# A change to a kernel

A Trainium2 kernel in raw Bass. Each change is traced through the code before it is run; then its result is given, and at the end why.

## The inputs

From the reference program:

~~~python
D_MODEL = 1024
BATCH = 1
SEQ = 512
DEPTH = 1
DEC_BATCH = 8
DEC_SEQ = 16
PAST_LEN = 1024
CHUNK = 64
CONV_W = 4
LRU_WIDTH = 1024
LRU_HEADS = 8
LRU_BLOCK = LRU_WIDTH // LRU_HEADS
LRU_C = 8.0
D_INNER = 2 * D_MODEL
SSD_HEAD_DIM = 64
SSD_HEADS = D_INNER // SSD_HEAD_DIM
SSD_GROUPS = 4
HEADS_PER_GROUP = SSD_HEADS // SSD_GROUPS
D_STATE = 128
SSD_CONV_DIM = D_INNER + 2 * SSD_GROUPS * D_STATE
N_BRANCH = 2
FFN_DIM = 2816
EPS = 1e-6
IN_COLS = 2 * LRU_WIDTH + D_INNER + SSD_CONV_DIM + SSD_HEADS + N_BRANCH * D_MODEL
kernel_name = 'hybrid_rglru_ssd_macaron_stream_step'
~~~

The reference program's inputs, by name, type and shape:

~~~text
x_prompt: float32 [1, 512, 1024]
x_sample: float32 [8, 16, 1024]
state_lru_conv: float32 [1, 8, 3, 1024]
state_lru_h: float32 [1, 8, 1024]
state_ssd_conv: float32 [1, 8, 3, 3072]
state_ssd_h: float32 [1, 8, 32, 64, 128]
norm_ffn1_g: float32 [1, 1024]
ffn1_w_up: float32 [1, 1024, 5632]
ffn1_w_down: float32 [1, 2816, 1024]
norm_mix_g: float32 [1, 1024]
w_in: float32 [1, 1024, 9248]
b_gate: float32 [1, 2048]
lru_conv_w: float32 [1, 4, 1024]
lru_conv_b: float32 [1, 1024]
lru_w_rg: float32 [1, 8, 128, 128]
lru_b_rg: float32 [1, 1024]
lru_w_ig: float32 [1, 8, 128, 128]
lru_b_ig: float32 [1, 1024]
lru_lambda: float32 [1, 1024]
ssd_conv_w: float32 [1, 4, 3072]
ssd_conv_b: float32 [1, 3072]
ssd_dt_bias: float32 [1, 32]
ssd_A_log: float32 [1, 32]
ssd_D: float32 [1, 32]
ssd_norm_g: float32 [1, 2048]
w_br_lru: float32 [1, 1024, 1024]
w_br_ssd: float32 [1, 2048, 1024]
w_out: float32 [1, 1024, 1024]
norm_ffn2_g: float32 [1, 1024]
ffn2_w_up: float32 [1, 1024, 5632]
ffn2_w_down: float32 [1, 2816, 1024]
norm_final_g: float32 [1024]
~~~

## The kernel

This version passes the check below. Parts that the changes do not touch are left out, as marked.

~~~python
from contextlib import ExitStack
import concourse.bass as bass
from concourse import mybir
F32 = mybir.dt.float32
F32R = mybir.dt.float32r
ACT = mybir.ActivationFunctionType
ALU = mybir.AluOpType
P = 128
D_MODEL = 1024
SEQ, DEC_B, DEC_L = 512, 8, 16
TOK = SEQ + DEC_B * DEC_L
HALF = TOK // 2
KT = D_MODEL // P
NT = TOK // P
FFN = 2816
FFN_GROUPS = [8, 8, 6]
HEADS, HD, NS = 32, 64, 128
GROUPS, HPG = 4, 8
PAIRS = HPG // 2
D_INNER = 2048
CONV_TILES = KT + 24
COL_GATE, COL_Z, COL_XBC, COL_DT, COL_MIX = 1024, 2048, 4096, 7168, 7200
HIST = 3
EXT_P = HIST + SEQ
EXT = EXT_P + DEC_B * (HIST + DEC_L)
TAIL = HIST * (1 + DEC_B)
EPS = 1e-6
TINY = 1e-30
GELU_C, GELU_A = 0.7978845608028654, 0.044715
UP_UNITS = [2 * n for n in FFN_GROUPS]
FFN_UNITS = sum(UP_UNITS) + 8 * len(FFN_GROUPS)
PRE_OUTS = 2 + 2 * NT
U_FFN1, O_FFN1 = 0, PRE_OUTS
U_LRU, O_LRU = U_FFN1 + FFN_UNITS, O_FFN1 + FFN_UNITS
U_DT, O_DT = U_LRU + 2 * KT, O_LRU + 2 * KT
GRP_UNITS, GRP_OUTS = 18, 30
UG_Z, UG_MIX, UG_BR = 6, 10, 14
OG_Z = 6
OG_MIX = (10, 15, 20, 21)
OG_OLD, OG_NEW = (11, 16), (13, 18)
OG_BR = 22
U_GRP, O_GRP = U_DT + 1, O_DT + 1
U_MRG, O_MRG = U_GRP + GROUPS * GRP_UNITS, O_GRP + GROUPS * GRP_OUTS
U_OUT, O_OUT = U_MRG + KT, O_MRG + KT
O_TAIL = O_OUT + KT
TAIL_OUTS = 5
U_FFN2, O_FFN2 = U_OUT + KT, O_TAIL + TAIL_OUTS
U_END, O_FIN = U_FFN2 + FFN_UNITS, O_FFN2 + FFN_UNITS
V_SCW, V_SCB, V_LCB = 0, 96, 120
V_LCW, V_BR, V_BI, V_LAM, V_NF1, V_NMIX, V_NF2, V_SNG, V_BG = (128 + x for x in (0, 32, 40, 48, 56, 64, 72, 80, 96))
V_SET1 = 112
def norm_index(kind):
    return {"ffn1": 0, "mix": 1, "grp": 2, "ffn2": 2 + GROUPS}[kind]
SQ_FFN1, SQ_MIX, SQ_GRP, SQ_FFN2 = 0, KT, 2 * KT, 2 * KT + GROUPS * PAIRS
LV_P, LV_Q, LV_LA, LV_IX, LV_V, LV_U0, LV_AH, LV_U1, LV_A0, LV_SCAN, LV_Y = range(1, 12)
LV = 11
LA_G2, LA_TR, LA_TI, LA_TG, LA_A, LA_T2, LA_A2, LA_SQ = range(1, 9)
LA = 8
SA_BT, SA_L, SA_ES = 1, 2, 3
SA = 3
SV_CBM, SV_XD, SV_XDD, SV_G, SV_T1, SV_T2, SV_Y, SV_H0, SV_H1 = range(1, 10)
SV, SV_GRP = 9, 4 * 9 + 7
SP_XT, SP_CB, SP_SEG, SP_YD, SP_E, SP_YO, SP_ST = range(1, 8)
SP, SP_GRP = 7, 4 * 7 + 6
DT_V, DT_A = 16, 8
N_PARAMS, N_CONST = 17, 18
SEMAPHORES = """const xin0 xin1 xin2 xin3 xin4 params w_in0 w_in1 w_hi_done w_lo_done out_ready out_free
sq_done sq_summed rs_act rs_step xn_done xh_done xl_done ff_th ff_hi ff_lo start_v start_a
hist_in ext_in conv tail_in wg_in gates_mm lru_v lru_a htail_in spill e_out eg_in
dt_v dt_a dt_p gtr xb_th xb_out z_th z_out eq_mm eq_cp m_built ht_zero ssd_p ssd_a ssd_v bseq
h0_in hs_step hs_out hp_mm hp_cp hp_out yz acc_zero gate_th gate_out gate_in0 gate_in1 mg_b mg_v yl_hi_done yl_lo_done
mh_done ml_done reload tails_out gfin fin_a fin_v y_dma""".split()
def feature_tile(buf, i):
    return buf[:, bass.ds(i, 1), :].rearrange("p o n -> p (o n)")
def halves(ap):
    return ap.rearrange("p (h c) -> p h c", h=2)
def sampled(ap):
    return ap.rearrange("p (b c) -> p b c", b=DEC_B)
def layer(nc, x_prompt, x_sample, state_lru_conv, state_lru_h, state_ssd_conv, state_ssd_h,
# ... lines 80 to 86 left out
    with ctx:
        def sb(stack, name, shape, dt=F32):
            return stack.enter_context(nc.sbuf_tensor(name, shape, dt))
        s = {n: ctx.enter_context(nc.semaphore(n)) for n in SEMAPHORES}
        resid = sb(ctx, "resid", [P, KT, TOK])
        act_hi = sb(ctx, "act_hi", [P, KT, TOK], F32R)
        act_lo = sb(ctx, "act_lo", [P, KT, TOK], F32R)
# ... lines 94 to 97 left out
        ones = sb(ctx, "ones", [P, P])
# ... lines 99 to 111 left out
        squares = sb(ctx, "squares", [P, 2, TOK])
        rstd = sb(ctx, "rstd", [P, TOK])
        rtmp = sb(ctx, "rtmp", [P, TOK])
        rvar = sb(ctx, "rvar", [P, TOK])
# ... lines 116 to 127 left out
            tail_rows = sb(sc, "tail_rows", [TAIL, CONV_TILES * P])
            htail_rows = sb(sc, "htail_rows", [1 + DEC_B, D_MODEL])
# ... lines 130 to 133 left out
        mix = ExitStack()
# ... lines 135 to 161 left out
        eq = sb(mix, "eq", [P, PAIRS * (DEC_B + 1)])
        xf = sb(mix, "xf", [P, PAIRS + 2, TOK])
# ... lines 164 to 178 left out
        y_t = squares[:, 0, 0:512].rearrange("p (q l) -> p q l", q=PAIRS)
# ... lines 180 to 183 left out
        pu = [ctx.enter_context(nc.psum_tensor(f"pu{i}", [P, 2, 512], F32)) for i in range(2)]
        pn = [ctx.enter_context(nc.psum_tensor(f"pn{i}", [P, 2, 512], F32)) for i in range(2)]
        x_spill = nc.dram_tensor("x_spill", [P, KT * TOK], F32, kind="Internal").ap()
        e_spill = nc.dram_tensor("e_spill", [HEADS, TOK], F32, kind="Internal").ap()
        gate_spill = nc.dram_tensor("gate_spill", [KT, P, 2 * TOK], F32, kind="Internal").ap()
        gate_buf = (rtmp[:, :], ext[:, HIST:HIST + TOK], ext[:, HIST:HIST + TOK], rtmp[:, :])
        def v(col, n=1):
            return vec[:, bass.ds(col, n)]
        def out(o):
            return pu[o % 2][:, :, 0:HALF]
        FFNS = ((U_FFN1, O_FFN1, 0, ffn1_w_up[0], ffn1_w_down[0]),
                (U_FFN2, O_FFN2, 22, ffn2_w_up[0], ffn2_w_down[0]))
        W_IN = w_in[0]
# ... lines 197 to 199 left out
        def ffn_plan(u, o, ci):
            for gi, n in enumerate(FFN_GROUPS):
                yield gi, n, u, o, ci, u + 2 * n, o + 2 * n
                u, o, ci = u + 2 * n + KT, o + 2 * n + KT, ci + n
# ... lines 204 to 206 left out
            def load(k, base, per, i, src, nk=KT, wide=False):
                side = (base + k) % 2
                if not (isinstance(i, int) and base + per * i + k < 2):
                    sp.wait_ge(s["w_lo_done"], per * i + (base + k - 1))
                dst = w_raw[:, side, 0:nk, :]
                if wide:
                    dst = w_raw[:, side, :, :].rearrange("p (k two) c -> p k (two c)", two=2)
                sp.dma_start(dst, src).then_inc(s[f"w_in{side}"], 16)
            def cols(w, c, k0=0, nk=KT, width=P):
                return w[k0 * P:(k0 + nk) * P, bass.ds(c, width)].rearrange("(k p) c -> p k c", p=P)
# ... lines 217 to 272 left out
        def _(pool):
            steps = [0]
            def chain(ins):
                steps[0] += 1
                ins.then_inc(s["const"], 1)
                pool.wait_ge(s["const"], steps[0])
# ... lines 279 to 306 left out
            def history(n, c):
                pool.wait_ge(s["conv"], n * 7 + 1)
                dst = ext[:, EXT_P:EXT].rearrange("p (b c) -> p b c", b=DEC_B)[:, :, 0:HIST]
                src = hist[:, bass.ds(c, 1), :].rearrange("p o (b w) -> p (o b) w", b=DEC_B)
                pool.tensor_copy(dst, src).then_inc(s["hist_in"], 1)
            def last_rows(n, c):
                pool.wait_ge(s["ext_in"], n * 3 + 3)
                dst = tail[:, bass.ds(c, 1), :].rearrange("p o w -> p (o w)")
                pool.tensor_copy(dst[:, 0:HIST], ext[:, SEQ:EXT_P]).then_inc(s["tail_in"], 1)
                src = ext[:, EXT_P:EXT].rearrange("p (b c) -> p b c", b=DEC_B)[:, :, DEC_L:DEC_L + HIST]
                pool.tensor_copy(dst[:, HIST:TAIL].rearrange("p (b w) -> p b w", b=DEC_B), src).then_inc(s["tail_in"], 1)
                pool.wait_ge(s["tail_in"], n * 2 + 2)
# ... lines 319 to 338 left out
                def load_state(qq):
                    for a in range(2):
                        pool.dma_start(h0[:, a, :, :], h_src[bass.ds(g * PAIRS + (2 * qq + a), 1)].rearrange(
                            "o r b n -> r (o b) n")).then_inc(s["h0_in"], 16)
# ... lines 343 to 364 left out
                pool.wait_ge(s["hs_out"], g * 64 + 64)
                pool.wait_ge(s["hp_out"], g * 16 + 16)
                pool.wait_ge(s["gate_out"], g * 64 + 48)
            pool.wait_ge(s["out_free"], O_OUT)
            pool.dma_start(x_res[:, :, :].rearrange("p k t -> p (k t)"), x_spill).then_inc(s["reload"], 16)
            pool.wait_ge(s["out_free"], O_TAIL + TAIL_OUTS)
            pool.dma_start(lru_conv_p[0, 0], tail_rows[0:HIST, 0:D_MODEL]).then_inc(s["tails_out"], 16)
            pool.dma_start(ssd_conv_p[0, 0], tail_rows[0:HIST, D_MODEL:]).then_inc(s["tails_out"], 16)
            pool.dma_start(lru_conv_s[0].rearrange("b w c -> (b w) c"), tail_rows[HIST:TAIL, 0:D_MODEL]).then_inc(s["tails_out"], 16)
            pool.dma_start(ssd_conv_s[0].rearrange("b w c -> (b w) c"), tail_rows[HIST:TAIL, D_MODEL:]).then_inc(s["tails_out"], 16)
# ... lines 375 to 380 left out
        def _(pe):
            def open_out(o):
                if not (isinstance(o, int) and o < 2):
                    pe.wait_ge(s["out_free"], o - 1)
            def products(dst, side, tiles, hi, lo, ready=None):
                n, at, ins = 3 * len(tiles), 0, None
                for k, c in tiles:
                    if ready:
                        ready(k)
                    for w, a in ((w_hi, hi), (w_hi, lo), (w_lo, hi)):
                        for h in range(2):
                            ins = pe.matmul(dst[:, h, :], w[:, side, c, :], a[:, k, h * HALF:(h + 1) * HALF],
                                            start=(at == 0), stop=(at == n - 1))
                        at += 1
                ins.then_inc(s["out_ready"], 1)
            def unit(ub, ob, per_u, per_o, i, hi, lo, nk=KT, ready=None):
                pe.wait_ge(s["w_lo_done"], i * per_u + (ub + 1))
                open_out(i * per_o + ob)
                products(out(ob), ub % 2, [(t, t) for t in range(nk)], hi, lo, ready)
            def norm_sum(sq0, count):
                for k in range(count):
                    pe.wait_ge(s["sq_done"], sq0 + (k + 1))
                    for h in range(2):
                        ins = pe.matmul(pn[0][:, h, 0:HALF], ones[:, :],
                                        squares[:, k % 2, h * HALF:(h + 1) * HALF],
                                        start=(k == 0), stop=(k == count - 1))
                    ins.then_inc(s["sq_summed"], 1)
            def ffn(u, o, ci, sq0):
                norm_sum(sq0, KT)
                def cut(k):
                    pe.wait_ge(s["xl_done"], sq0 + (k + 1))
                for gi, n, uu, ou, cc, ud, od in ffn_plan(u, o, ci):
                    with pe.Fori(0, n) as i:
                        for k in range(2):
                            unit(uu + k, ou + k, 2, 2, i, act_hi, act_lo,
                                 ready=cut if gi == 0 and k == 0 else None)
                    def hidden(k):
                        if k >= n - 2:
                            pe.wait_ge(s["ff_lo"], cc + (k + 1))
                    with pe.Fori(0, KT // 2) as i:
                        for k in range(2):
                            unit(ud + k, od + k, 2, 2, i, h_hi, h_lo, n, ready=hidden if k == 0 else None)
# ... lines 423 to 440 left out
            for c in range(KT):
                ins = pe.transpose(pu[1][:, 1, c * DEC_B:(c + 1) * DEC_B], h0_rows[:, c * P:(c + 1) * P],
                                   ident[0:DEC_B, 0:DEC_B])
            ins.then_inc(s["out_ready"], 1)
            ffn(U_FFN1, O_FFN1, 0, SQ_FFN1)
            norm_sum(SQ_MIX, KT)
            with pe.Fori(0, KT) as j:
                for k in range(2):
                    unit(U_LRU + k, O_LRU + k, 2, 2, j, act_hi, act_lo,
                         ready=(lambda t: pe.wait_ge(s["xl_done"], SQ_MIX + t + 1)) if k == 0 else None)
                pe.wait_ge(s["wg_in"], j * 32 + 32)
                pe.wait_ge(s["conv"], j * 7 + 8)
# ... lines 453 to 472 left out
            with pe.Fori(0, GROUPS) as g:
                def grp_unit(k, nk=KT):
                    unit(U_GRP + k, O_GRP + k, GRP_UNITS, GRP_OUTS, g, act_hi, act_lo)
                def sv(t, step):
                    pe.wait_ge(s["ssd_v"], g * SV_GRP + (SV * t + step))
                def scores(t):
                    tile = slice(t * P, (t + 1) * P)
                    if t == 0:
                        pe.wait_ge(s["xb_out"], g * 6 + 6)
                    else:
                        sv(t - 1, SV_Y)
                    for q in range(PAIRS):
                        ins = pe.transpose(pn[0][:, 0, q * P:(q + 1) * P], xf[:, q, tile], ident[:, :])
                    ins.then_inc(s["ssd_p"], 1)
# ... lines 487 to 502 left out
                def inner(t):
                    sv(t, SV_G)
                    for h in range(HPG):
                        r = HD * (h % 2)
                        ins = pe.matmul(pn[0][r:r + HD, 0, (h // 2) * P:(h // 2 + 1) * P], xd[:, h, :], lmat[:, h, :],
                                        start=True, stop=True)
                    ins.then_inc(s["ssd_p"], 1)
                    for q in range(PAIRS):
                        ins = pe.matmul(pn[1][:, 0, q * P:(q + 1) * P], sel[:, q, :], e_g[:, t * P:(t + 1) * P],
                                        start=True, stop=True)
                    ins.then_inc(s["ssd_p"], 1)
                def gate_unit(f):
                    unit(U_GRP + UG_MIX + f, O_GRP + OG_MIX[f], GRP_UNITS, GRP_OUTS, g, act_hi, act_lo)
# ... lines 516 to 550 left out
                for qq in range(2):
# ... lines 552 to 567 left out
                    for a in range(2):
# ... lines 569 to 571 left out
                        for b in range(2):
                            ins = pe.matmul(pu[o % 2][:, b, :], xdd[:, 2 * q:2 * q + 2, :].rearrange("p h d -> p (h d)"),
                                            b_seq[:, 4 * b:4 * b + 4, :].rearrange("p b n -> p (b n)"),
                                            start=True, stop=True)
                        ins.then_inc(s["out_ready"], 1)
                    gate_unit(1 + qq)
                norm_sum(g * PAIRS + SQ_GRP, PAIRS)
                gate_unit(3)
                for r in range(4):
                    pe.wait_ge(s["w_lo_done"], g * GRP_UNITS + (U_GRP + UG_BR + r + 1))
# ... lines 582 to 587 left out
            with pe.Fori(0, KT // 2) as i:
                for m in range(2):
                    unit(U_MRG + m, O_MRG + m, 2, 2, i, yl_hi, yl_lo,
                         ready=(lambda t: pe.wait_ge(s["yl_lo_done"], t + 1)) if m == 0 else None)
            with pe.Fori(0, KT // 2) as i:
                for k in range(2):
                    unit(U_OUT + k, O_OUT + k, 2, 2, i, act_hi, act_lo,
                         ready=(lambda t: pe.wait_ge(s["ml_done"], t + 1)) if k == 0 else None)
            for a in range(4):
                o = O_TAIL + a
                open_out(o)
# ... lines 599 to 603 left out
            for b in range(KT):
                ins = pe.transpose(pu[o % 2][0:1 + DEC_B, b // 4, (b % 4) * P:(b % 4 + 1) * P], h_tail[:, b, :], ident[:, :])
            ins.then_inc(s["out_ready"], 1)
            ffn(U_FFN2, O_FFN2, 22, SQ_FFN2)
            pe.wait_ge(s["out_free"], O_FIN)
            for t in range(NT):
                o = O_FIN + t
# ... lines 611 to 615 left out
        def _(act):
            def cut_weights(u, per, i):
                side = u % 2
                act.wait_ge(s[f"w_in{side}"], i * (8 * per) + 16 * (u // 2 + 1))
                act.activation(w_hi[:, side, :, :], w_raw[:, side, :, :], ACT.Copy).then_inc(s["w_hi_done"], 1)
            def take(u, o, per_u, per_o, i, ahead=True):
                act.wait_ge(s["out_ready"], i * per_o + (o + 1))
                if ahead:
                    cut_weights(u + 2, per_u, i)
            def norm(n, sq0, src, count, scale, ready):
                for k in range(count):
                    ready(k)
                    if k >= 2:
                        act.wait_ge(s["sq_summed"], sq0 + (k - 1))
                    act.activation(squares[:, k % 2, :], src[:, k, :], ACT.Square).then_inc(s["sq_done"], 1)
                act.wait_ge(s["sq_summed"], sq0 + count)
                act.activation(halves(rtmp[:, :]), pn[0][:, :, 0:HALF], ACT.Ln, scale=scale,
                               bias=eps_col[:, 0:1]).then_inc(s["rs_act"], 1)
                act.wait_ge(s["rs_act"], n * 2 + 1)
                act.activation(rstd[:, :], rtmp[:, :], ACT.Exp, scale=-0.5).then_inc(s["rs_act"], 1)
            def norm_cut(sq0, count, hi):
                for k in range(count):
                    act.wait_ge(s["xn_done"], sq0 + (k + 1))
                    act.activation(hi[:, k, :], squares[:, k % 2, :], ACT.Copy).then_inc(s["xh_done"], 1)
            def ffn(u, o, ci, n_norm, sq0, final):
                norm(n_norm, sq0, resid, KT, 1.0 / D_MODEL, lambda k: act.wait_ge(s["out_free"], o))
                norm_cut(sq0, KT, act_hi)
                for gi, n, uu, ou, cc, ud, od in ffn_plan(u, o, ci):
                    with act.Fori(0, n) as i:
                        take(uu, ou, 2, 2, i)
                        act.activation(halves(ff_t[:, :]), out(ou), ACT.Tanh, scale=0.5).then_inc(s["ff_th"], 1)
                        take(uu + 1, ou + 1, 2, 2, i)
                        act.wait_ge(s["out_free"], i * 2 + (ou + 2))
                        act.activation(feature_tile(h_hi, i), ff_h[:, :], ACT.Copy).then_inc(s["ff_hi"], 1)
                    last = final and gi == len(FFN_GROUPS) - 1
                    with act.Fori(0, KT // 2 - (1 if last else 0)) as i:
                        for k in range(2):
                            take(ud + k, od + k, 2, 2, i)
            rows = [(ssd_conv_w[0].rearrange("w (k p) -> (w k) p", p=P), 0, 0),
                    (ssd_conv_b[0].rearrange("(k p) -> k p", p=P), 0, V_SCB),
                    (lru_conv_b[0].rearrange("(k p) -> k p", p=P), 0, V_LCB),
                    (lru_conv_w[0].rearrange("w (k p) -> (w k) p", p=P), 1, V_LCW - 128)]
# ... lines 658 to 675 left out
            act.wait_ge(s["start_a"], 1)
            act.activation(lam_t[:, 1, :], lam_t[:, 0, :], ACT.Exp, scale=-1.0).then_inc(s["start_a"], 1)
            act.wait_ge(s["start_v"], 2)
            act.activation(lam_t[:, 3, :], lam_t[:, 2, :], ACT.Ln).then_inc(s["start_a"], 1)
            ffn(U_FFN1, O_FFN1, 0, 0, SQ_FFN1, False)
            norm(1, SQ_MIX, resid, KT, 1.0 / D_MODEL, lambda k: act.wait_ge(s["out_free"], O_LRU))
            norm_cut(SQ_MIX, KT, act_hi)
            def to_ext(o, per_o, i, n):
                act.wait_ge(s["hist_in"], n + 2)
                act.activation(ext[:, HIST:HIST + HALF], pu[o % 2][:, 0, 0:HALF], ACT.Copy).then_inc(s["ext_in"], 1)
                act.activation(ext[:, HIST + HALF:EXT_P], pu[o % 2][:, 1, 0:SEQ - HALF], ACT.Copy).then_inc(s["ext_in"], 1)
                act.activation(ext[:, EXT_P:EXT].rearrange("p (b c) -> p b c", b=DEC_B)[:, :, HIST:],
                               sampled(pu[o % 2][:, 1, SEQ - HALF:HALF]), ACT.Copy).then_inc(s["ext_in"], 1)
            with act.Fori(0, KT) as j:
                def lv(step):
                    act.wait_ge(s["lru_v"], j * LV + step)
                def la(step):
                    act.wait_ge(s["lru_a"], j * LA + step)
# ... lines 694 to 726 left out
            with act.Fori(0, GROUPS) as g:
                def silu_z(q):
                    k = UG_Z + q
                    take(U_GRP + k, O_GRP + k, GRP_UNITS, GRP_OUTS, g)
                    act.wait_ge(s["out_free"], g * GRP_OUTS + (O_GRP + k))
                    act.activation(halves(rtmp[:, :]), out(O_GRP + k), ACT.Tanh, scale=0.5).then_inc(s["z_th"], 1)
                def gate(f):
                    m, kind = divmod(f, 2)
                    o = O_GRP + OG_MIX[f]
                    take(U_GRP + UG_MIX + f, o, GRP_UNITS, GRP_OUTS, g)
                    act.wait_ge(s["out_free"], g * GRP_OUTS + o)
                    if f > 0:
                        act.wait_ge(s["gate_out"], g * 64 + 16 * f)
                    act.activation(halves(gate_buf[f]), out(o), ACT.Tanh, scale=0.5,
                                   bias=v(g * 2 + (V_BG + kind * KT + m))).then_inc(s["gate_th"], 1)
                def gate_store(f):
                    m, kind = divmod(f, 2)
                    act.wait_ge(s["out_free"], g * GRP_OUTS + (O_GRP + OG_MIX[f] + 1))
                    act.dma_start(gate_spill[bass.ds(g * 2 + m, 1), :, kind * TOK:(kind + 1) * TOK].rearrange(
                        "o p t -> p (o t)"), gate_buf[f]).then_inc(s["gate_out"], 16)
# ... lines 747 to 774 left out
                    if qq == 0:
                        gate(1)
                        gate_store(1)
                def squared(k):
                    act.wait_ge(s["yz"], g * PAIRS + (k + 1))
                    if k == 2:
                        gate(2)
                        gate_store(2)
                norm(g + 2, g * PAIRS + SQ_GRP, xf, PAIRS, 0.25 / 512, squared)
                norm_cut(g * PAIRS + SQ_GRP, PAIRS, yn_hi)
                gate(3)
                gate_store(3)
# ... lines 787 to 792 left out
            with act.Fori(0, KT // 2) as i:
                for m in range(2):
                    take(U_MRG + m, O_MRG + m, 2, 2, i)
            for k in range(KT):
                act.wait_ge(s["mg_v"], k + 3)
                act.activation(act_hi[:, k, :], resid[:, k, :], ACT.Copy).then_inc(s["mh_done"], 1)
            with act.Fori(0, KT // 2) as i:
                for k in range(2):
                    take(U_OUT + k, O_OUT + k, 2, 2, i)
            ffn(U_FFN2, O_FFN2, 22, 2 + GROUPS, SQ_FFN2, True)
            for t in range(NT):
                act.wait_ge(s["out_ready"], O_FIN + t + 1)
                if t:
                    act.wait_ge(s["fin_a"], 2 * t - 1)
# ... lines 807 to 811 left out
        def _(dve):
            def stt(dst, a, scalar, b, op0, op1):
                return dve.scalar_tensor_tensor(out=dst, in0=a, scalar=scalar, in1=b, op0=op0, op1=op1)
            def cut_weights(u, per, i):
                side = u % 2
                dve.wait_ge(s["w_hi_done"], i * per + (u + 1))
                dve.tensor_tensor(w_lo[:, side, :, :], w_raw[:, side, :, :], w_hi[:, side, :, :].bitcast(F32),
                                  ALU.subtract).then_inc(s["w_lo_done"], 1)
            def take(u, o, per_u, per_o, i, ahead=True):
                if ahead:
                    cut_weights(u + 2, per_u, i)
                dve.wait_ge(s["out_ready"], i * per_o + (o + 1))
            def norm(n, sq0, src, count, scale, gain, hi, lo):
                dve.wait_ge(s["rs_act"], n * 2 + 2)
                var, r, t = rvar[:, :], rstd[:, :], rtmp[:, :]
                steps = [lambda: dve.tensor_scalar(halves(var), pn[0][:, :, 0:HALF], scale, EPS, ALU.mult, ALU.add),
                         lambda: dve.tensor_tensor(t, var, r, ALU.mult),
                         lambda: dve.tensor_tensor(t, t, r, ALU.mult),
                         lambda: dve.tensor_scalar(t, t, -0.5, 1.5, ALU.mult, ALU.add),
                         lambda: dve.tensor_tensor(r, r, t, ALU.mult)]
                for j, step in enumerate(steps):
                    step().then_inc(s["rs_step"], 1)
                    dve.wait_ge(s["rs_step"], n * 5 + (j + 1))
                def rest(k):
                    dve.wait_ge(s["xh_done"], sq0 + (k + 1))
                    dve.tensor_tensor(lo[:, k, :], squares[:, k % 2, :], hi[:, k, :].bitcast(F32),
                                      ALU.subtract).then_inc(s["xl_done"], 1)
                for k in range(count):
                    if k >= 2:
                        rest(k - 2)
                        dve.wait_ge(s["xl_done"], sq0 + (k - 1))
                    stt(squares[:, k % 2, :], src[:, k, :], v(gain(k)), r, ALU.mult, ALU.mult).then_inc(s["xn_done"], 1)
                for k in range(count - 2, count):
                    rest(k)
            def ffn(u, o, ci, n_norm, sq0, gain, final):
                norm(n_norm, sq0, resid, KT, 1.0 / D_MODEL, lambda k: gain + k, act_hi, act_lo)
                for gi, n, uu, ou, cc, ud, od in ffn_plan(u, o, ci):
                    with dve.Fori(0, n) as i:
                        take(uu, ou, 2, 2, i)
                        dve.wait_ge(s["ff_th"], i + (cc + 1))
                        stt(halves(ff_a[:, :]), halves(ff_t[:, :]), 1.0, out(ou), ALU.add, ALU.mult).then_inc(s["out_free"], 1)
                        take(uu + 1, ou + 1, 2, 2, i)
                        dve.wait_ge(s["out_free"], i * 2 + (ou + 1))
                        dve.tensor_tensor(halves(ff_h[:, :]), halves(ff_a[:, :]), out(ou + 1), ALU.mult).then_inc(s["out_free"], 1)
                        dve.wait_ge(s["ff_hi"], i + (cc + 1))
                        dve.tensor_tensor(feature_tile(h_lo, i), ff_h[:, :], feature_tile(h_hi, i).bitcast(F32),
                                          ALU.subtract).then_inc(s["ff_lo"], 1)
                    last = final and gi == len(FFN_GROUPS) - 1
                    def down(i, k, ahead=True):
                        take(ud + k, od + k, 2, 2, i, ahead)
                        r = halves(feature_tile(resid, i * 2 + k))
                        stt(r, out(od + k), 0.25, r, ALU.mult, ALU.add).then_inc(s["out_free"], 1)
                    with dve.Fori(0, KT // 2 - (1 if last else 0)) as i:
                        for k in range(2):
                            down(i, k)
                    if last:
                        for k in range(2):
                            down(KT // 2 - 1, k, False)
            def chained(name, base, ins, j):
                ins.then_inc(s[name], 1)
                dve.wait_ge(s[name], base + j)
# ... lines 873 to 882 left out
            dve.tensor_copy(hist[:, :, :].rearrange("p (b c) w -> p b (c w)", b=2), pu[0][:, :, 0:384]).then_inc(s["out_free"], 1)
            dve.wait_ge(s["out_ready"], 2 * NT + 2)
            chained("start_v", 0, dve.tensor_copy(vec[:, :], pu[1][:, 0, 0:240]), 1)
            dve.tensor_copy(h0_lru[:, :, :].rearrange("p k b -> p (k b)"), pu[1][:, 1, 0:KT * DEC_B]).then_inc(s["out_free"], 1)
# ... lines 887 to 897 left out
            chained("start_v", 0, dve.tensor_scalar(lru_c[:, :], lt[7], -4.0, None, ALU.mult), 9)
            for n, (a, b) in enumerate(((V_SCW, V_SCB + 24), (V_BR, V_BI + KT), (V_SNG, V_BG + 2 * KT))):
                chained("start_v", 0, dve.tensor_scalar(vec[:, a:b], vec[:, a:b], 0.5, None, ALU.mult), 10 + n)
            ffn(U_FFN1, O_FFN1, 0, 0, SQ_FFN1, V_NF1, False)
            norm(1, SQ_MIX, resid, KT, 1.0 / D_MODEL, lambda k: V_NMIX + k, act_hi, act_lo)
            dve.wait_ge(s["spill"], 16)
            def convolve(dst, n, per_o, i, o, w, step, bias):
                dve.wait_ge(s["ext_in"], n * 3 + 3)
                es_ = ext[:, EXT_P:EXT].rearrange("p (b c) -> p b c", b=DEC_B)
                dp, ds = dst[:, 0:SEQ], sampled(dst[:, SEQ:TOK])
                dve.tensor_scalar(dp, ext[:, 0:SEQ], v(w), v(bias), ALU.mult, ALU.add).then_inc(s["out_free"], 1)
# ... lines 909 to 918 left out
                def lv(step):
                    dve.wait_ge(s["lru_v"], j * LV + step)
                def la(step):
                    dve.wait_ge(s["lru_a"], j * LA + step)
                def done(ins):
                    ins.then_inc(s["lru_v"], 1)
# ... lines 925 to 952 left out
            dve.tensor_scalar(halves(dt_x[:, :]), out(O_DT)[0:HEADS], head_vec[:, 0:1], None, ALU.add).then_inc(s["out_free"], 1)
# ... lines 954 to 973 left out
            with dve.Fori(0, GROUPS) as g:
                def done(ins):
                    ins.then_inc(s["ssd_v"], 1)
                def sp_(t, step):
                    dve.wait_ge(s["ssd_p"], g * SP_GRP + (SP * t + step))
                def sa(t, step):
                    dve.wait_ge(s["ssd_a"], g * (SA * NT) + (SA * t + step))
                def sv(t, step):
                    dve.wait_ge(s["ssd_v"], g * SV_GRP + (SV * t + step))
                def per_head(ap):
                    return ap.unsqueeze(2).to_broadcast([P, HPG, HD])
                def silu_z(q):
                    k = UG_Z + q
                    take(U_GRP + k, O_GRP + k, GRP_UNITS, GRP_OUTS, g)
                    dve.wait_ge(s["z_th"], g * PAIRS + (q + 1))
                    stt(halves(sz[:, q, :]), halves(rtmp[:, :]), 1.0, out(O_GRP + k), ALU.add, ALU.mult).then_inc(s["out_free"], 1)
                def gate(f):
                    take(U_GRP + UG_MIX + f, O_GRP + OG_MIX[f], GRP_UNITS, GRP_OUTS, g)
                    dve.wait_ge(s["gate_th"], g * 4 + (f + 1))
                    dve.tensor_scalar(gate_buf[f], gate_buf[f], 1.0, None, ALU.add).then_inc(s["out_free"], 1)
# ... lines 994 to 1002 left out
                for t in range(NT):
# ... lines 1004 to 1034 left out
                                dve.tensor_tensor(hv, hv, pu[o % 2][:, :, :], ALU.add).then_inc(s["out_free"], 1)
# ... lines 1036 to 1041 left out
                    sv(t, SV_T1)
                    done(dve.tensor_tensor(yv, yv, pn[0][:, 0, :], ALU.add))
                    sv(t, SV_T2)
                    for q in range(PAIRS):
                        c = q * (DEC_B + 1) + DEC_B
                        ins = stt(xf[:, q, tile], xf[:, q, tile], eq[:, c:c + 1], y_t[:, q, :], ALU.mult, ALU.add)
                    done(ins)
                    if t < NT - 1:
                        done(dve.tensor_tensor(ht[:, :, :], ht[:, :, :], per_head(e_tot[:, t, bass.ds(g * HPG, HPG)]), ALU.mult))
                        sv(t, SV_H0)
                        sp_(t, SP_ST)
                        hv = ht[:, :, :].rearrange("p h d -> p (h d)")
                        done(dve.tensor_tensor(hv, hv, pn[1][:, 1, :], ALU.add))
                    if t == NT - 2:
                        dve.wait_ge(s["hp_mm"], g + 1)
                        dve.tensor_copy(hp_rows[:, :, :].rearrange("p q n -> p (q n)"), pn[1][:, 1, :]).then_inc(s["hp_cp"], 1)
                sv(NT - 1, SV_Y)
                for q in range(PAIRS):
                    dve.tensor_tensor(xf[:, q, :], xf[:, q, :], sz[:, q, :], ALU.mult).then_inc(s["yz"], 1)
                gate(2)
                norm(g + 2, g * PAIRS + SQ_GRP, xf, PAIRS, 0.25 / 512, lambda k: g * PAIRS + (V_SNG + k), yn_hi, yn_lo)
                gate(3)
                dve.wait_ge(s["acc_zero"], 1)
# ... lines 1065 to 1071 left out
                        dve.tensor_tensor(acc, acc, out(o), ALU.add).then_inc(s["out_free"], 1)
# ... lines 1073 to 1078 left out
            with dve.Fori(0, KT // 2) as i:
                for m in range(2):
# ... lines 1081 to 1084 left out
                    dve.tensor_tensor(halves(m_a[:, :]), halves(gates[:, m, 0:TOK]), out(O_MRG + m), ALU.mult).then_inc(s["out_free"], 1)
                    dve.wait_ge(s["out_free"], i * 2 + (O_MRG + m + 1))
                    dve.wait_ge(s["mg_b"], i * 2 + (m + 1))
                    dve.tensor_tensor(feature_tile(resid, i * 2 + m), m_a[:, :], m_b[:, :], ALU.add).then_inc(s["mg_v"], 1)
            for k in range(KT):
                dve.wait_ge(s["mh_done"], k + 1)
                dve.tensor_tensor(act_lo[:, k, :], resid[:, k, :], act_hi[:, k, :].bitcast(F32), ALU.subtract).then_inc(s["ml_done"], 1)
            dve.wait_ge(s["reload"], 16)
            dve.wait_ge(s["ml_done"], KT)
            with dve.Fori(0, KT // 2) as i:
                for k in range(2):
                    take(U_OUT + k, O_OUT + k, 2, 2, i)
                    stt(halves(feature_tile(resid, i * 2 + k)), out(O_OUT + k), 0.5,
                        halves(feature_tile(x_res, i * 2 + k)), ALU.mult, ALU.add).then_inc(s["out_free"], 1)
            for a in range(5):
                o = O_TAIL + a
                dve.wait_ge(s["out_ready"], o + 1)
                dst, rows_ = (tail_rows[:, a * D_MODEL:(a + 1) * D_MODEL], TAIL) if a < 4 else (htail_rows[:, :], 1 + DEC_B)
                dve.tensor_copy(dst.rearrange("p (b c) -> p b c", b=2), pu[o % 2][0:rows_, :, :]).then_inc(s["out_free"], 1)
            ffn(U_FFN2, O_FFN2, 22, 2 + GROUPS, SQ_FFN2, V_NF2, True)
            dve.wait_ge(s["gfin"], 16)
            for t in range(NT):
# ... lines 1107 to 1119 left out
_INS = ['x_prompt', 'x_sample', 'state_lru_conv', 'state_lru_h', 'state_ssd_conv', 'state_ssd_h',
# ... lines 1121 to 1124 left out
_OUTS = [(1, SEQ, D_MODEL), (DEC_B, DEC_L, D_MODEL),
         (1, 1, HIST, D_MODEL), (1, 1, D_MODEL), (1, 1, HIST, 24 * P), (1, 1, HEADS, HD, NS),
         (1, DEC_B, HIST, D_MODEL), (1, DEC_B, D_MODEL), (1, DEC_B, HIST, 24 * P), (1, DEC_B, HEADS, HD, NS)]
def kernel(**inputs):
# ... lines 1129 to 1134 left out
    for name in _INS:
        a = _np.ascontiguousarray(inputs[name])
        arrays[f"in_{name}_dram"] = a
        args.append(nc.dram_tensor(f"in_{name}_dram", a.shape, _mybir.dt.from_np(a.dtype), kind="ExternalInput").ap())
    for i, shape in enumerate(_OUTS):
        args.append(nc.dram_tensor(f"out_{i}_dram", shape, _mybir.dt.float32, kind="ExternalOutput").ap())
# ... lines 1141 to 1144 left out
~~~

## The check

Each version is built for the chip and then run in the instruction-level simulator with its race detector on. The run must end, and the outputs must be finite and agree with the reference within bounds. A version can fail by a data race, a semaphore race, a deadlock, NaN or inf, wrong values, a read of memory that it has not written, or a refusal by the build. The simulator fills memory that was never written with NaN and refuses most reads of bytes that still belong to an earlier tile.

## Change 1, to the kernel above

~~~diff
--- before.py
+++ after.py
@@ -41,16 +41,13 @@
 OG_BR = 22
 U_GRP, O_GRP = U_DT + 1, O_DT + 1
 U_MRG, O_MRG = U_GRP + GROUPS * GRP_UNITS, O_GRP + GROUPS * GRP_OUTS
-U_OUT, O_OUT = U_MRG + KT, O_MRG + KT
-O_TAIL = O_OUT + KT
-TAIL_OUTS = 5
-U_FFN2, O_FFN2 = U_OUT + KT, O_TAIL + TAIL_OUTS
+O_TAIL, TAIL_OUTS = O_MRG + KT, 5
+U_OUT, O_OUT = U_MRG + KT, O_TAIL + TAIL_OUTS
+U_FFN2, O_FFN2 = U_OUT + KT, O_OUT + KT
 U_END, O_FIN = U_FFN2 + FFN_UNITS, O_FFN2 + FFN_UNITS
 V_SCW, V_SCB, V_LCB = 0, 96, 120
 V_LCW, V_BR, V_BI, V_LAM, V_NF1, V_NMIX, V_NF2, V_SNG, V_BG = (128 + x for x in (0, 32, 40, 48, 56, 64, 72, 80, 96))
 V_SET1 = 112
-def norm_index(kind):
-    return {"ffn1": 0, "mix": 1, "grp": 2, "ffn2": 2 + GROUPS}[kind]
 SQ_FFN1, SQ_MIX, SQ_GRP, SQ_FFN2 = 0, KT, 2 * KT, 2 * KT + GROUPS * PAIRS
 LV_P, LV_Q, LV_LA, LV_IX, LV_V, LV_U0, LV_AH, LV_U1, LV_A0, LV_SCAN, LV_Y = range(1, 12)
 LV = 11
@@ -58,14 +55,14 @@
 LA = 8
 SA_BT, SA_L, SA_ES = 1, 2, 3
 SA = 3
-SV_CBM, SV_XD, SV_XDD, SV_G, SV_T1, SV_T2, SV_Y, SV_H0, SV_H1 = range(1, 10)
+SV_CBM, SV_XD, SV_XDD, SV_G, SV_T1, SV_T2, SV_H0, SV_H1, SV_Y = range(1, 10)
 SV, SV_GRP = 9, 4 * 9 + 7
 SP_XT, SP_CB, SP_SEG, SP_YD, SP_E, SP_YO, SP_ST = range(1, 8)
 SP, SP_GRP = 7, 4 * 7 + 6
 DT_V, DT_A = 16, 8
 N_PARAMS, N_CONST = 17, 18
 SEMAPHORES = """const xin0 xin1 xin2 xin3 xin4 params w_in0 w_in1 w_hi_done w_lo_done out_ready out_free
-sq_done sq_summed rs_act rs_step xn_done xh_done xl_done ff_th ff_hi ff_lo start_v start_a
+sq_clear sq_done sq_added sq_summed rs_act rs_step xn_done xh_done xl_done ff_th ff_hi ff_lo start_v start_a
 hist_in ext_in conv tail_in wg_in gates_mm lru_v lru_a htail_in spill e_out eg_in
 dt_v dt_a dt_p gtr xb_th xb_out z_th z_out eq_mm eq_cp m_built ht_zero ssd_p ssd_a ssd_v bseq
 h0_in hs_step hs_out hp_mm hp_cp hp_out yz acc_zero gate_th gate_out gate_in0 gate_in1 mg_b mg_v yl_hi_done yl_lo_done
@@ -365,7 +362,7 @@
                 pool.wait_ge(s["hs_out"], g * 64 + 64)
                 pool.wait_ge(s["hp_out"], g * 16 + 16)
                 pool.wait_ge(s["gate_out"], g * 64 + 48)
-            pool.wait_ge(s["out_free"], O_OUT)
+            pool.wait_ge(s["out_free"], O_TAIL)
             pool.dma_start(x_res[:, :, :].rearrange("p k t -> p (k t)"), x_spill).then_inc(s["reload"], 16)
             pool.wait_ge(s["out_free"], O_TAIL + TAIL_OUTS)
             pool.dma_start(lru_conv_p[0, 0], tail_rows[0:HIST, 0:D_MODEL]).then_inc(s["tails_out"], 16)
@@ -397,16 +394,14 @@
                 pe.wait_ge(s["w_lo_done"], i * per_u + (ub + 1))
                 open_out(i * per_o + ob)
                 products(out(ob), ub % 2, [(t, t) for t in range(nk)], hi, lo, ready)
-            def norm_sum(sq0, count):
-                for k in range(count):
-                    pe.wait_ge(s["sq_done"], sq0 + (k + 1))
-                    for h in range(2):
-                        ins = pe.matmul(pn[0][:, h, 0:HALF], ones[:, :],
-                                        squares[:, k % 2, h * HALF:(h + 1) * HALF],
-                                        start=(k == 0), stop=(k == count - 1))
-                    ins.then_inc(s["sq_summed"], 1)
+            def norm_sum(sq_end):
+                pe.wait_ge(s["sq_added"], sq_end)
+                for h in range(2):
+                    ins = pe.matmul(pn[0][:, h, 0:HALF], ones[:, :], rvar[:, h * HALF:(h + 1) * HALF],
+                                    start=True, stop=True)
+                ins.then_inc(s["sq_summed"], 1)
             def ffn(u, o, ci, sq0):
-                norm_sum(sq0, KT)
+                norm_sum(sq0 + KT)
                 def cut(k):
                     pe.wait_ge(s["xl_done"], sq0 + (k + 1))
                 for gi, n, uu, ou, cc, ud, od in ffn_plan(u, o, ci):
@@ -443,7 +438,7 @@
                                    ident[0:DEC_B, 0:DEC_B])
             ins.then_inc(s["out_ready"], 1)
             ffn(U_FFN1, O_FFN1, 0, SQ_FFN1)
-            norm_sum(SQ_MIX, KT)
+            norm_sum(SQ_MIX + KT)
             with pe.Fori(0, KT) as j:
                 for k in range(2):
                     unit(U_LRU + k, O_LRU + k, 2, 2, j, act_hi, act_lo,
@@ -480,7 +475,7 @@
                     if t == 0:
                         pe.wait_ge(s["xb_out"], g * 6 + 6)
                     else:
-                        sv(t - 1, SV_Y)
+                        sv(t - 1, SV_T2)
                     for q in range(PAIRS):
                         ins = pe.transpose(pn[0][:, 0, q * P:(q + 1) * P], xf[:, q, tile], ident[:, :])
                     ins.then_inc(s["ssd_p"], 1)
@@ -575,7 +570,7 @@
                                             start=True, stop=True)
                         ins.then_inc(s["out_ready"], 1)
                     gate_unit(1 + qq)
-                norm_sum(g * PAIRS + SQ_GRP, PAIRS)
+                norm_sum(g * PAIRS + (SQ_GRP + PAIRS))
                 gate_unit(3)
                 for r in range(4):
                     pe.wait_ge(s["w_lo_done"], g * GRP_UNITS + (U_GRP + UG_BR + r + 1))
@@ -589,10 +584,6 @@
                 for m in range(2):
                     unit(U_MRG + m, O_MRG + m, 2, 2, i, yl_hi, yl_lo,
                          ready=(lambda t: pe.wait_ge(s["yl_lo_done"], t + 1)) if m == 0 else None)
-            with pe.Fori(0, KT // 2) as i:
-                for k in range(2):
-                    unit(U_OUT + k, O_OUT + k, 2, 2, i, act_hi, act_lo,
-                         ready=(lambda t: pe.wait_ge(s["ml_done"], t + 1)) if k == 0 else None)
             for a in range(4):
                 o = O_TAIL + a
                 open_out(o)
@@ -604,6 +595,10 @@
             for b in range(KT):
                 ins = pe.transpose(pu[o % 2][0:1 + DEC_B, b // 4, (b % 4) * P:(b % 4 + 1) * P], h_tail[:, b, :], ident[:, :])
             ins.then_inc(s["out_ready"], 1)
+            with pe.Fori(0, KT // 2) as i:
+                for k in range(2):
+                    unit(U_OUT + k, O_OUT + k, 2, 2, i, act_hi, act_lo,
+                         ready=(lambda t: pe.wait_ge(s["ml_done"], t + 1)) if k == 0 else None)
             ffn(U_FFN2, O_FFN2, 22, SQ_FFN2)
             pe.wait_ge(s["out_free"], O_FIN)
             for t in range(NT):
@@ -622,13 +617,12 @@
                 act.wait_ge(s["out_ready"], i * per_o + (o + 1))
                 if ahead:
                     cut_weights(u + 2, per_u, i)
-            def norm(n, sq0, src, count, scale, ready):
-                for k in range(count):
-                    ready(k)
-                    if k >= 2:
-                        act.wait_ge(s["sq_summed"], sq0 + (k - 1))
-                    act.activation(squares[:, k % 2, :], src[:, k, :], ACT.Square).then_inc(s["sq_done"], 1)
-                act.wait_ge(s["sq_summed"], sq0 + count)
+            def square_tile(sq, side, src):
+                if not (isinstance(sq, int) and sq < 2):
+                    act.wait_ge(s["sq_added"], sq - 1)
+                act.activation(squares[:, side, :], src, ACT.Square).then_inc(s["sq_done"], 1)
+            def norm_rstd(n, scale):
+                act.wait_ge(s["sq_summed"], n + 1)
                 act.activation(halves(rtmp[:, :]), pn[0][:, :, 0:HALF], ACT.Ln, scale=scale,
                                bias=eps_col[:, 0:1]).then_inc(s["rs_act"], 1)
                 act.wait_ge(s["rs_act"], n * 2 + 1)
@@ -638,7 +632,7 @@
                     act.wait_ge(s["xn_done"], sq0 + (k + 1))
                     act.activation(hi[:, k, :], squares[:, k % 2, :], ACT.Copy).then_inc(s["xh_done"], 1)
             def ffn(u, o, ci, n_norm, sq0, final):
-                norm(n_norm, sq0, resid, KT, 1.0 / D_MODEL, lambda k: act.wait_ge(s["out_free"], o))
+                norm_rstd(n_norm, 1.0 / D_MODEL)
                 norm_cut(sq0, KT, act_hi)
                 for gi, n, uu, ou, cc, ud, od in ffn_plan(u, o, ci):
                     with act.Fori(0, n) as i:
@@ -651,6 +645,9 @@
                     with act.Fori(0, KT // 2 - (1 if last else 0)) as i:
                         for k in range(2):
                             take(ud + k, od + k, 2, 2, i)
+                            if gi == len(FFN_GROUPS) - 1 and not final:
+                                act.wait_ge(s["out_free"], i * 2 + (od + k + 1))
+                                square_tile(i * 2 + (SQ_MIX + k), k, feature_tile(resid, i * 2 + k))
             rows = [(ssd_conv_w[0].rearrange("w (k p) -> (w k) p", p=P), 0, 0),
                     (ssd_conv_b[0].rearrange("(k p) -> k p", p=P), 0, V_SCB),
                     (lru_conv_b[0].rearrange("(k p) -> k p", p=P), 0, V_LCB),
@@ -677,8 +674,11 @@
             act.activation(lam_t[:, 1, :], lam_t[:, 0, :], ACT.Exp, scale=-1.0).then_inc(s["start_a"], 1)
             act.wait_ge(s["start_v"], 2)
             act.activation(lam_t[:, 3, :], lam_t[:, 2, :], ACT.Ln).then_inc(s["start_a"], 1)
+            act.wait_ge(s["out_free"], 2 * NT)
+            for k in range(KT):
+                square_tile(SQ_FFN1 + k, k % 2, resid[:, k, :])
             ffn(U_FFN1, O_FFN1, 0, 0, SQ_FFN1, False)
-            norm(1, SQ_MIX, resid, KT, 1.0 / D_MODEL, lambda k: act.wait_ge(s["out_free"], O_LRU))
+            norm_rstd(1, 1.0 / D_MODEL)
             norm_cut(SQ_MIX, KT, act_hi)
             def to_ext(o, per_o, i, n):
                 act.wait_ge(s["hist_in"], n + 2)
@@ -775,12 +775,12 @@
                     if qq == 0:
                         gate(1)
                         gate_store(1)
-                def squared(k):
+                for k in range(PAIRS):
                     act.wait_ge(s["yz"], g * PAIRS + (k + 1))
-                    if k == 2:
-                        gate(2)
-                        gate_store(2)
-                norm(g + 2, g * PAIRS + SQ_GRP, xf, PAIRS, 0.25 / 512, squared)
+                    square_tile(g * PAIRS + (SQ_GRP + k), k % 2, xf[:, k, :])
+                gate(2)
+                gate_store(2)
+                norm_rstd(g + 2, 0.25 / 512)
                 norm_cut(g * PAIRS + SQ_GRP, PAIRS, yn_hi)
                 gate(3)
                 gate_store(3)
@@ -793,12 +793,14 @@
             with act.Fori(0, KT // 2) as i:
                 for m in range(2):
                     take(U_MRG + m, O_MRG + m, 2, 2, i)
-            for k in range(KT):
-                act.wait_ge(s["mg_v"], k + 3)
-                act.activation(act_hi[:, k, :], resid[:, k, :], ACT.Copy).then_inc(s["mh_done"], 1)
+                    act.wait_ge(s["mg_v"], i * 2 + (m + 3))
+                    act.activation(feature_tile(act_hi, i * 2 + m), feature_tile(resid, i * 2 + m),
+                                   ACT.Copy).then_inc(s["mh_done"], 1)
             with act.Fori(0, KT // 2) as i:
                 for k in range(2):
                     take(U_OUT + k, O_OUT + k, 2, 2, i)
+                    act.wait_ge(s["out_free"], i * 2 + (O_OUT + k + 1))
+                    square_tile(i * 2 + (SQ_FFN2 + k), k, feature_tile(resid, i * 2 + k))
             ffn(U_FFN2, O_FFN2, 22, 2 + GROUPS, SQ_FFN2, True)
             for t in range(NT):
                 act.wait_ge(s["out_ready"], O_FIN + t + 1)
@@ -821,17 +823,24 @@
                 if ahead:
                     cut_weights(u + 2, per_u, i)
                 dve.wait_ge(s["out_ready"], i * per_o + (o + 1))
+            def clear_sum(n):
+                dve.memset(rvar[:, :], 0.0).then_inc(s["sq_clear"], 1)
+                dve.wait_ge(s["sq_clear"], n + 1)
+            def add_square(sq, side):
+                dve.wait_ge(s["sq_done"], sq + 1)
+                dve.tensor_tensor(rvar[:, :], rvar[:, :], squares[:, side, :], ALU.add).then_inc(s["sq_added"], 1)
+                dve.wait_ge(s["sq_added"], sq + 1)
             def norm(n, sq0, src, count, scale, gain, hi, lo):
+                var, r, t = rvar[:, :], rstd[:, :], rtmp[:, :]
+                def step(j, ins):
+                    ins.then_inc(s["rs_step"], 1)
+                    dve.wait_ge(s["rs_step"], n * 4 + j)
+                dve.wait_ge(s["sq_summed"], n + 1)
+                step(1, dve.tensor_scalar(halves(var), pn[0][:, :, 0:HALF], -0.5 * scale, -0.5 * EPS, ALU.mult, ALU.add))
                 dve.wait_ge(s["rs_act"], n * 2 + 2)
-                var, r, t = rvar[:, :], rstd[:, :], rtmp[:, :]
-                steps = [lambda: dve.tensor_scalar(halves(var), pn[0][:, :, 0:HALF], scale, EPS, ALU.mult, ALU.add),
-                         lambda: dve.tensor_tensor(t, var, r, ALU.mult),
-                         lambda: dve.tensor_tensor(t, t, r, ALU.mult),
-                         lambda: dve.tensor_scalar(t, t, -0.5, 1.5, ALU.mult, ALU.add),
-                         lambda: dve.tensor_tensor(r, r, t, ALU.mult)]
-                for j, step in enumerate(steps):
-                    step().then_inc(s["rs_step"], 1)
-                    dve.wait_ge(s["rs_step"], n * 5 + (j + 1))
+                step(2, dve.tensor_tensor(t, var, r, ALU.mult))
+                step(3, dve.tensor_tensor(t, t, r, ALU.mult))
+                step(4, stt(r, t, 1.5, r, ALU.add, ALU.mult))
                 def rest(k):
                     dve.wait_ge(s["xh_done"], sq0 + (k + 1))
                     dve.tensor_tensor(lo[:, k, :], squares[:, k % 2, :], hi[:, k, :].bitcast(F32),
@@ -861,6 +870,10 @@
                         take(ud + k, od + k, 2, 2, i, ahead)
                         r = halves(feature_tile(resid, i * 2 + k))
                         stt(r, out(od + k), 0.25, r, ALU.mult, ALU.add).then_inc(s["out_free"], 1)
+                        if gi == len(FFN_GROUPS) - 1 and not final:
+                            add_square(i * 2 + (SQ_MIX + k), k)
+                    if gi == len(FFN_GROUPS) - 1 and not final:
+                        clear_sum(1)
                     with dve.Fori(0, KT // 2 - (1 if last else 0)) as i:
                         for k in range(2):
                             down(i, k)
@@ -898,6 +911,9 @@
             chained("start_v", 0, dve.tensor_scalar(lru_c[:, :], lt[7], -4.0, None, ALU.mult), 9)
             for n, (a, b) in enumerate(((V_SCW, V_SCB + 24), (V_BR, V_BI + KT), (V_SNG, V_BG + 2 * KT))):
                 chained("start_v", 0, dve.tensor_scalar(vec[:, a:b], vec[:, a:b], 0.5, None, ALU.mult), 10 + n)
+            clear_sum(0)
+            for k in range(KT):
+                add_square(SQ_FFN1 + k, k % 2)
             ffn(U_FFN1, O_FFN1, 0, 0, SQ_FFN1, V_NF1, False)
             norm(1, SQ_MIX, resid, KT, 1.0 / D_MODEL, lambda k: V_NMIX + k, act_hi, act_lo)
             dve.wait_ge(s["spill"], 16)
@@ -1042,22 +1058,25 @@
                     sv(t, SV_T1)
                     done(dve.tensor_tensor(yv, yv, pn[0][:, 0, :], ALU.add))
                     sv(t, SV_T2)
-                    for q in range(PAIRS):
-                        c = q * (DEC_B + 1) + DEC_B
-                        ins = stt(xf[:, q, tile], xf[:, q, tile], eq[:, c:c + 1], y_t[:, q, :], ALU.mult, ALU.add)
-                    done(ins)
                     if t < NT - 1:
                         done(dve.tensor_tensor(ht[:, :, :], ht[:, :, :], per_head(e_tot[:, t, bass.ds(g * HPG, HPG)]), ALU.mult))
                         sv(t, SV_H0)
                         sp_(t, SP_ST)
                         hv = ht[:, :, :].rearrange("p h d -> p (h d)")
                         done(dve.tensor_tensor(hv, hv, pn[1][:, 1, :], ALU.add))
+                    for q in range(PAIRS):
+                        c = q * (DEC_B + 1) + DEC_B
+                        ins = stt(xf[:, q, tile], xf[:, q, tile], eq[:, c:c + 1], y_t[:, q, :], ALU.mult, ALU.add)
+                    done(ins)
                     if t == NT - 2:
                         dve.wait_ge(s["hp_mm"], g + 1)
                         dve.tensor_copy(hp_rows[:, :, :].rearrange("p q n -> p (q n)"), pn[1][:, 1, :]).then_inc(s["hp_cp"], 1)
                 sv(NT - 1, SV_Y)
                 for q in range(PAIRS):
                     dve.tensor_tensor(xf[:, q, :], xf[:, q, :], sz[:, q, :], ALU.mult).then_inc(s["yz"], 1)
+                clear_sum(g + 2)
+                for q in range(PAIRS):
+                    add_square(g * PAIRS + (SQ_GRP + q), q % 2)
                 gate(2)
                 norm(g + 2, g * PAIRS + SQ_GRP, xf, PAIRS, 0.25 / 512, lambda k: g * PAIRS + (V_SNG + k), yn_hi, yn_lo)
                 gate(3)
@@ -1086,21 +1105,23 @@
                     dve.wait_ge(s["out_free"], i * 2 + (O_MRG + m + 1))
                     dve.wait_ge(s["mg_b"], i * 2 + (m + 1))
                     dve.tensor_tensor(feature_tile(resid, i * 2 + m), m_a[:, :], m_b[:, :], ALU.add).then_inc(s["mg_v"], 1)
-            for k in range(KT):
-                dve.wait_ge(s["mh_done"], k + 1)
-                dve.tensor_tensor(act_lo[:, k, :], resid[:, k, :], act_hi[:, k, :].bitcast(F32), ALU.subtract).then_inc(s["ml_done"], 1)
+                    dve.wait_ge(s["mh_done"], i * 2 + (m + 1))
+                    dve.tensor_tensor(feature_tile(act_lo, i * 2 + m), feature_tile(resid, i * 2 + m),
+                                      feature_tile(act_hi, i * 2 + m).bitcast(F32), ALU.subtract).then_inc(s["ml_done"], 1)
+            for a in range(5):
+                o = O_TAIL + a
+                dve.wait_ge(s["out_ready"], o + 1)
+                dst, rows_ = (tail_rows[:, a * D_MODEL:(a + 1) * D_MODEL], TAIL) if a < 4 else (htail_rows[:, :], 1 + DEC_B)
+                dve.tensor_copy(dst.rearrange("p (b c) -> p b c", b=2), pu[o % 2][0:rows_, :, :]).then_inc(s["out_free"], 1)
             dve.wait_ge(s["reload"], 16)
             dve.wait_ge(s["ml_done"], KT)
+            clear_sum(2 + GROUPS)
             with dve.Fori(0, KT // 2) as i:
                 for k in range(2):
                     take(U_OUT + k, O_OUT + k, 2, 2, i)
                     stt(halves(feature_tile(resid, i * 2 + k)), out(O_OUT + k), 0.5,
                         halves(feature_tile(x_res, i * 2 + k)), ALU.mult, ALU.add).then_inc(s["out_free"], 1)
-            for a in range(5):
-                o = O_TAIL + a
-                dve.wait_ge(s["out_ready"], o + 1)
-                dst, rows_ = (tail_rows[:, a * D_MODEL:(a + 1) * D_MODEL], TAIL) if a < 4 else (htail_rows[:, :], 1 + DEC_B)
-                dve.tensor_copy(dst.rearrange("p (b c) -> p b c", b=2), pu[o % 2][0:rows_, :, :]).then_inc(s["out_free"], 1)
+                    add_square(i * 2 + (SQ_FFN2 + k), k)
             ffn(U_FFN2, O_FFN2, 22, 2 + GROUPS, SQ_FFN2, V_NF2, True)
             dve.wait_ge(s["gfin"], 16)
             for t in range(NT):
~~~

### Trace

1. The hunks in order.
 - Constants: O_TAIL and TAIL_OUTS move before O_OUT; `norm_index` is removed.
 - Constants: SV_Y moves from 7 to 9, SV_H0 from 8 to 7, SV_H1 from 9 to 8. SV and SV_GRP are untouched.
 - Semaphores: `sq_clear` and `sq_added` are added.
 - Pool: the reload waits on O_TAIL.
 - PE: `norm_sum` is one product of `ones` with `rvar` into pn[0]; `scores` waits SV_T2; the tail transposes precede the U_OUT units.
 - ACT: `square_tile` and `norm_rstd` replace `norm`; squares are taken inside the down, group and U_OUT loops; `mh_done` moves into the merge loop.
 - DVE: `clear_sum` and `add_square` on rvar; `norm` has four steps, the first reading pn[0] after `sq_summed`; the state update precedes the Y step; `ml_done` moves into the merge loop; the tails come earlier.

2. Output numbering. Does the swap of tails and U_OUT keep the counts? O_TAIL = O_MRG + 8, O_OUT = O_TAIL + 5, O_FFN2 = O_OUT + 8, so the total equals the old one. PE issues merge, tails, U_OUT in that order, and DVE frees them in that order. O_OUT changes parity, but `out(o)` is `pu[o % 2]` on every engine with loop stride 2. The weight units U keep their order. Consistent.

3. Square chain for norm 0. DVE runs `memset(rvar)`, waits `sq_clear` ≥ 1, then waits `sq_done` ≥ 1. ACT squares tiles 0 and 1 freely; tile 2 waits `sq_added` ≥ 1, tile 7 waits ≥ 6. DVE adds up to `sq_added` = 8. PE waits `sq_added` ≥ 8, reads rvar, and raises `sq_summed` to 1. Every link is signalled by the instruction that produces the data, so the bytes are ready.

4. Norm 1 in the last down loop. SQ_MIX = 8. For i=0, k=0, ACT waits `out_free` od+1, then `sq_added` ≥ 7, and squares; DVE waits `sq_done` ≥ 9 after its own `stt`. The last trip, i=3, k=1, has sq = 15 and ends at `sq_added` = 16. DVE's `take` cuts weights from `w_hi_done`, which ACT gives before its square, so there is no cycle. `clear_sum(1)` comes after PE's rvar read, since DVE passed `sq_summed` ≥ 1 in norm 0. Closed.

5. The rvar and rsqrt arithmetic. Step 1 makes -0.5(scale·s + EPS); steps 2 and 3 multiply by r twice; step 4 is (t + 1.5)·r. This is the same Newton step as before. `rs_step` advances 4 per norm, matching `n * 4 + j`. rvar is overwritten only after `sq_summed`, so PE's read of it is finished. The rtmp write follows `rs_act` n*2+2. The values hold.

6. pn[0] read by two engines. ACT's `Ln` waits `sq_summed` ≥ n+1, and DVE's step 1 now waits the same value; formerly it waited `rs_act` n*2+2. Nothing orders these two reads of the same two banks. The Trainium skill's PSUM page counts ScalarE and VectorE reads of one bank and quadrant at once as a collision, reads against reads included. On the chip this is a hazard at norm 0. Whether the simulator's detector reports two reads is not shown by the printed lines. It stays as an open, possible fault.

7. SSD step numbers on a tile that carries the state. For t=0 the DVE order is T1=5, T2=6, then `ht` scale H0=7, `ht` add H1=8, then Y=9. The new constants match this order, and `SV * t` advances by 9. `scores(1)` waits SV_T2 of t=0, that is 6; the pn[0] read by the T2 addition is finished then, and the transposes read another tile of xf. Tiles 0 to 3 are consistent, and after t=3 `ssd_v` stands at 36 in group 0.

8. SSD step numbers on the last tile. NT = TOK // P = 640 // 128 = 5, so t=4 is last. The block under `if t < NT - 1:` is skipped, so neither H0 nor H1 increments. T2 is increment 6 and the Y `done(ins)` is increment 7. `ssd_v` reaches 36 + 7 = 43 in group 0, which is exactly SV_GRP = 4 * 9 + 7.

9. What does the wait after the loop ask for? `sv(NT - 1, SV_Y)` is `dve.wait_ge(s["ssd_v"], g * SV_GRP + (SV * t + step))`. With g=0, t=4, step=9 it asks 0 + 36 + 9 = 45. Under the old SV_Y = 7 it asked 43. Could something unseen supply two more? Part of the t loop is left out, but what is printed of it ends with the T2 wait at step 6 and the Y increment, and the unchanged SV_GRP of 43 is the stride that places the waits of the next groups. The old wait at 43 had to mean that Y was done. Two additional increments on tile 4 would have made both constants disagree with the passing kernel. The waiting engine is DVE itself, whose `done` is the one that raises `ssd_v`, and its next increment would come only in group 1, after this wait. The wait cannot be met.

10. Consequence. DVE stops in group 0 before the `yz` multiplications. ACT stops on `yz` ≥ 1, and PE in `norm_sum` on `sq_added` ≥ 20, which needs DVE's adds. Pool stands behind `gate_out`. Nothing else releases DVE.

11. Remaining places, briefly. Merge loop: ACT waits `mg_v` i*2+m+3, the old k+3 offset for the same feature; DVE then waits `mh_done` and writes act_lo. PE's U_OUT waits `ml_done`, and DVE waits `ml_done` ≥ 8 before it overwrites resid. The U_OUT squares use SQ_FFN2 = 32, and the group squares bring `sq_added` to 32 first. The last `clear_sum` argument 6 matches its order. These close on paper.

12. Weighing. The wait for 45 against a count of 43 is certain on every schedule and blocks the first group. The concurrent ACT and DVE reads of pn[0] come earlier in time but depend on the detector treating two reads as a conflict. The forecast is a hang in the SSD group loop, with the bank conflict as second possibility.

Verdict before the run: it deadlocks (chance of passing: 3 in 100).

### Result

The version failed with a data race.

~~~text
PsumBankConflict: PSUM bank conflict (core 0): Activation READ(pn0) and the earlier DVE READ(pn0) both use PSUM bank 4, partitions 0-31, and nothing orders them: the earlier instruction is DVE instruction #38 and engine Activation is only synchronized with DVE instructions through #37.
Prior Instruction I-5726 : DVE TensorScalarPtr wait:S[sq_summed]>=1 out=[dt.float32@rvar_set:[[640, 128], [1, 640]]] in=[dt.float32@pn0_set:[[1024, 128], [512, 2], [1, 320]], -0.00048828125, -0.0000005] op0=AluOpType.mult reverse0=False op1=AluOpType.add reverse1=False apply_transpose=False is_tensor_scalar_addr=False is_scalar_tensor_tensor=False is_tensor_tensor_scan=False negate_second_output=False  update:S[rs_step]++1
Current Instruction I-4577 : ACT Activation wait:S[sq_summed]>=1 out=[dt.float32@rtmp_set:[[640, 128], [1, 640]]] in=[dt.float32@pn0_set:[[1024, 128], [512, 2], [1, 320]], dt.float32@eps_col_set:[[1, 128], [1, 1]], 0.0009765625, 0] func=ActivationFunctionType.Ln  update:S[rs_act]++1
~~~

## Trying a fix

Step 6 found this: in norm 0, DVE's `tensor_scalar` and ACT's `Ln` both wait only `sq_summed` >= 1 before reading bank 4 of pn0. DVE must await `Ln` through `rs_act`. The wait for 45 against 43, found in step 9, is mended too.

~~~diff
--- before.py
+++ after.py
@@ -837,4 +837,5 @@
                     dve.wait_ge(s["rs_step"], n * 4 + j)
                 dve.wait_ge(s["sq_summed"], n + 1)
+                dve.wait_ge(s["rs_act"], n * 2 + 1)
                 step(1, dve.tensor_scalar(halves(var), pn[0][:, :, 0:HALF], -0.5 * scale, -0.5 * EPS, ALU.mult, ALU.add))
                 dve.wait_ge(s["rs_act"], n * 2 + 2)
@@ -1072,5 +1073,5 @@
                         dve.wait_ge(s["hp_mm"], g + 1)
                         dve.tensor_copy(hp_rows[:, :, :].rearrange("p q n -> p (q n)"), pn[1][:, 1, :]).then_inc(s["hp_cp"], 1)
-                sv(NT - 1, SV_Y)
+                dve.wait_ge(s["ssd_v"], g * SV_GRP + SV_GRP)
                 for q in range(PAIRS):
                     dve.tensor_tensor(xf[:, q, :], xf[:, q, :], sz[:, q, :], ALU.mult).then_inc(s["yz"], 1)
~~~

`rs_act` at n * 2 + 1 comes from `Ln`, which needs only `sq_summed`, so the reads are ordered without a cycle; `Exp` may still run beside DVE's first step. The group wait asks 43, 86, 129 and 172, the counts that the last tile reaches. Left-out lines may use the renumbered steps or share buffers with the moved tails and reload, which is the remaining risk. Chance of passing: 82 in 100.

The patched version passed the check.

The run confirms that the patched version is free of the reported conflict and completes; it was not run on a chip. The patch cures the fault: the `Ln` read ends before DVE's read, while `Exp` may still overlap step 1. Only the overlap of the two pn[0] reads is given up. The kept `sq_summed` wait is now implied by `rs_act`. The hunk for 43 was not tested alone, so it is not proven by itself.

## Why change 1 failed

Two engines may not access one PSUM bank and quadrant at once, reads against reads included; this comes from the message and the Trainium skill's PSUM page. In the passing kernel DVE waited for `rs_act` n*2+2, after both ACT steps, before its read, and that wait protected the pair.

The fault could show on a chip if the two reads overlap: the PSUM page measured ScalarE-read with VectorE-read collisions raising an error (status 1004) and mostly returning wrong data to the readers. This kernel on a chip was not run.

The trace in hindsight. Step 6 stated correctly that "Nothing orders these two reads of the same two banks", but then left the pair as "an open, possible fault". Step 12 ranked it second because it depended on "the detector treating two reads as a conflict". That the printed lines did not settle the detector's rule was true, but the ranking was the false step: the PSUM page includes reads against reads, and the run reported the conflict. The pair stands in norm 0, ahead of the group loop, so it is met first.

The count in steps 8 and 9 holds: tile 4 ends at 36 + 7 = 43, while `sv(NT - 1, SV_Y)` asks 36 + 9 = 45. This hang comes later and no run showed it, since the first run stopped at the conflict. The patched version asks for `g * SV_GRP + SV_GRP`, which is 43 in group 0.

To carry over. When a change moves a PSUM read to an earlier semaphore, list the accesses of the other engines to the same bank and quadrant, reads as well as writes, and check that each is ordered before or after the moved read. Engines released by that same semaphore come first. Rank such a pair by where it falls in the run, ahead of a later certain hang.
